# Seven-product FFN blocks: partial sums accumulated in PSUM, gate and up halves interleaved, and the weight loader's look-ahead reworked

A Trainium2 kernel in Tile, reviewed for correctness before it was run.

## The reference

~~~python
import math
import jax, jax.numpy as jnp
from jax import lax
import numpy as np
D_MODEL = 1024
BATCH = 1
SEQ = 512
DEPTH = 2
HEAD_DIM = 64
ATTN_Q_HEADS = D_MODEL // (2 * HEAD_DIM)
ATTN_KV_HEADS = max(1, ATTN_Q_HEADS // 4)
RET_HEADS = D_MODEL // (2 * HEAD_DIM)
ATTN_WIDTH = ATTN_Q_HEADS * HEAD_DIM
KV_WIDTH = ATTN_KV_HEADS * HEAD_DIM
RET_WIDTH = RET_HEADS * HEAD_DIM
MIX_WIDTH = ATTN_WIDTH + RET_WIDTH
IN_SPLITS = (ATTN_WIDTH,
             ATTN_WIDTH + KV_WIDTH,
             ATTN_WIDTH + 2 * KV_WIDTH,
             ATTN_WIDTH + 2 * KV_WIDTH + RET_WIDTH,
             ATTN_WIDTH + 2 * KV_WIDTH + 2 * RET_WIDTH,
             ATTN_WIDTH + 2 * KV_WIDTH + 3 * RET_WIDTH)
IN_WIDTH = ATTN_WIDTH + 2 * KV_WIDTH + 4 * RET_WIDTH
WINDOW = 128
ATTN_BLOCK = 128
RET_CHUNK = 128
ROPE_THETA = 10000.0
RET_THETA = 10000.0
D_FF = ((8 * D_MODEL // 3 + 127) // 128) * 128
LN_EPS = 1e-5
GN_EPS = 1e-6
DEEPNORM_ALPHA = (2 * DEPTH) ** 0.25
DEEPNORM_BETA = (8 * DEPTH) ** -0.25
kernel_name = "hybrid_swa_sink_retention_macaron_deepnorm"
def layer_norm(x, g, b):
    xf = x.astype(jnp.float32)
    mu = jnp.mean(xf, axis=-1, keepdims=True)
    var = jnp.mean(jnp.square(xf - mu), axis=-1, keepdims=True)
    return ((xf - mu) * lax.rsqrt(var + LN_EPS)).astype(x.dtype) * g + b
def swiglu_ffn(x, w_gu, w_down):
    a, u = jnp.split(x @ w_gu, 2, axis=-1)
    return (jax.nn.silu(a) * u) @ w_down
def rope_tables(seq):
    pos = jnp.arange(seq, dtype=jnp.float32)
    inv_freq = ROPE_THETA ** (-jnp.arange(0, HEAD_DIM, 2, dtype=jnp.float32) / HEAD_DIM)
    ang = pos[:, None] * inv_freq[None, :]
    return jnp.cos(ang), jnp.sin(ang)
def retention_rotation_tables(seq):
    pos = jnp.arange(seq, dtype=jnp.float32)
    ang_freq = 1.0 / (RET_THETA ** jnp.linspace(0.0, 1.0, HEAD_DIM // 2, dtype=jnp.float32))
    ang = pos[:, None] * ang_freq[None, :]
    return jnp.cos(ang), jnp.sin(ang)
def apply_rope(x, cos, sin):
    c = cos[:, None, :].astype(x.dtype)
    s = sin[:, None, :].astype(x.dtype)
    x1, x2 = jnp.split(x, 2, axis=-1)
    return jnp.concatenate([x1 * c - x2 * s, x2 * c + x1 * s], axis=-1)
def apply_pair_rotation(x, cos, sin):
    c = cos[:, None, :].astype(x.dtype)
    s = sin[:, None, :].astype(x.dtype)
    xe = x[..., 0::2]
    xo = x[..., 1::2]
    return jnp.stack([xe * c - xo * s, xo * c + xe * s], axis=-1).reshape(x.shape)
def sliding_window_sink_attention(q, k, v, sinks):
    B, S, Hq, D = q.shape
    Hkv = k.shape[2]
    G = Hq // Hkv
    C = ATTN_BLOCK
    N = S // C
    qb = (q * (HEAD_DIM ** -0.5)).reshape(B, N, C, Hkv, G, D)
    def with_prev_block(t):
        tb = t.reshape(B, N, C, Hkv, D)
        prev = jnp.pad(tb, ((0, 0), (1, 0), (0, 0), (0, 0), (0, 0)))[:, :-1]
        return jnp.concatenate([prev, tb], axis=2)
    kk = with_prev_block(k)
    vv = with_prev_block(v)
    s = jnp.einsum('bnqhgd,bnkhd->bnhgqk', qb, kk).astype(jnp.float32)
    q_idx = jnp.arange(C)[:, None]
    k_rel = jnp.arange(2 * C)[None, :] - C
    rel = q_idx - k_rel
    band = (rel >= 0) & (rel < WINDOW)
    valid = (jnp.arange(N)[:, None] * C + k_rel) >= 0
    mask = band[None, :, :] & valid[:, None, :]
    s = jnp.where(mask[None, :, None, None, :, :], s, -jnp.inf)
    sink = sinks.astype(jnp.float32).reshape(Hkv, G)[None, None, :, :, None, None]
    m = jnp.maximum(jnp.max(s, axis=-1, keepdims=True), sink)
    p = jnp.exp(s - m)
    denom = jnp.sum(p, axis=-1, keepdims=True) + jnp.exp(sink - m)
    o = jnp.einsum('bnhgqk,bnkhd->bnqhgd', (p / denom).astype(v.dtype), vv)
    return o.reshape(B, S, Hq * D)
def multiscale_retention(q, k, v, gate):
    B, S, H, D = q.shape
    C = RET_CHUNK
    N = S // C
    log_gamma = jnp.log1p(-jnp.exp2(-5.0 - jnp.arange(H, dtype=jnp.float32)))
    idx = jnp.arange(C, dtype=jnp.float32)
    diff = idx[:, None] - idx[None, :]
    decay = jnp.where(diff[None] >= 0,
                      jnp.exp(jnp.maximum(diff, 0.0)[None] * log_gamma[:, None, None]), 0.0)
    w_k = jnp.exp((C - 1.0 - idx)[None, :] * log_gamma[:, None])
    w_q = jnp.exp((idx + 1.0)[None, :] * log_gamma[:, None])
    g_chunk = jnp.exp(C * log_gamma)
    qc = q.reshape(B, N, C, H, D)
    kc = k.reshape(B, N, C, H, D)
    vc = v.reshape(B, N, C, H, D)
    scores = jnp.einsum('bnihd,bnjhd->bnhij', qc, kc) * decay
    intra = jnp.einsum('bnhij,bnjhe->bnihe', scores, vc)
    kv = jnp.einsum('bnjhd,hj,bnjhe->bnhde', kc, w_k, vc)
    def step(state, kv_n):
        return state * g_chunk[None, :, None, None] + kv_n, state
    init = jnp.zeros((B, H, D, D), dtype=kv.dtype)
    _, states = lax.scan(step, init, jnp.moveaxis(kv, 1, 0))
    states = jnp.moveaxis(states, 0, 1)
    cross = jnp.einsum('bnihd,hi,bnhde->bnihe', qc, w_q, states)
    o = (intra + cross).reshape(B, S, H, D).astype(jnp.float32)
    mu = jnp.mean(o, axis=-1, keepdims=True)
    var = jnp.mean(jnp.square(o - mu), axis=-1, keepdims=True)
    o = ((o - mu) * lax.rsqrt(var + GN_EPS)).reshape(B, S, H * D).astype(gate.dtype)
    return jax.nn.silu(gate) * o
def hybrid_mixer(x, w_in, w_out, sinks, rope_cos, rope_sin, ret_cos, ret_sin):
    B, S, _ = x.shape
    h = x @ w_in
    qa, ka, va, qr, kr, vr, gr = jnp.split(h, IN_SPLITS, axis=-1)
    qa = apply_rope(qa.reshape(B, S, ATTN_Q_HEADS, HEAD_DIM), rope_cos, rope_sin)
    ka = apply_rope(ka.reshape(B, S, ATTN_KV_HEADS, HEAD_DIM), rope_cos, rope_sin)
    va = va.reshape(B, S, ATTN_KV_HEADS, HEAD_DIM)
    y_attn = sliding_window_sink_attention(qa, ka, va, sinks)
    qr = apply_pair_rotation(qr.reshape(B, S, RET_HEADS, HEAD_DIM), ret_cos, ret_sin)
    kr = apply_pair_rotation(kr.reshape(B, S, RET_HEADS, HEAD_DIM), ret_cos, ret_sin) * (HEAD_DIM ** -0.5)
    y_ret = multiscale_retention(qr, kr, vr.reshape(B, S, RET_HEADS, HEAD_DIM), gr)
    return jnp.concatenate([y_attn, y_ret], axis=-1) @ w_out
def setup_inputs(seed: int = 0) -> dict:
    key = jax.random.key(seed)
    ks = jax.random.split(key, 16)
    f32 = jnp.float32
    x = jax.random.normal(ks[0], (BATCH, SEQ, D_MODEL), f32)
    col_scale = jnp.concatenate([
        jnp.ones((ATTN_WIDTH + KV_WIDTH,), f32),
        jnp.full((KV_WIDTH,), DEEPNORM_BETA, f32),
        jnp.ones((2 * RET_WIDTH,), f32),
        jnp.full((RET_WIDTH,), DEEPNORM_BETA, f32),
        jnp.ones((RET_WIDTH,), f32)])
    w_in = jax.random.normal(ks[1], (DEPTH, D_MODEL, IN_WIDTH), f32) * (D_MODEL ** -0.5) * col_scale
    w_out = jax.random.normal(ks[2], (DEPTH, MIX_WIDTH, D_MODEL), f32) * (MIX_WIDTH ** -0.5) * DEEPNORM_BETA
    attn_sinks = 0.5 * jax.random.normal(ks[3], (DEPTH, ATTN_Q_HEADS), f32)
    ffn1_w_gu = jax.random.normal(ks[4], (DEPTH, D_MODEL, 2 * D_FF), f32) * (D_MODEL ** -0.5) * DEEPNORM_BETA
    ffn1_w_down = jax.random.normal(ks[5], (DEPTH, D_FF, D_MODEL), f32) * (D_FF ** -0.5) * DEEPNORM_BETA
    ffn2_w_gu = jax.random.normal(ks[6], (DEPTH, D_MODEL, 2 * D_FF), f32) * (D_MODEL ** -0.5) * DEEPNORM_BETA
    ffn2_w_down = jax.random.normal(ks[7], (DEPTH, D_FF, D_MODEL), f32) * (D_FF ** -0.5) * DEEPNORM_BETA
    ln1_g = 1.0 + 0.02 * jax.random.normal(ks[8], (DEPTH, D_MODEL), f32)
    ln1_b = 0.02 * jax.random.normal(ks[9], (DEPTH, D_MODEL), f32)
    ln2_g = 1.0 + 0.02 * jax.random.normal(ks[10], (DEPTH, D_MODEL), f32)
    ln2_b = 0.02 * jax.random.normal(ks[11], (DEPTH, D_MODEL), f32)
    ln3_g = 1.0 + 0.02 * jax.random.normal(ks[12], (DEPTH, D_MODEL), f32)
    ln3_b = 0.02 * jax.random.normal(ks[13], (DEPTH, D_MODEL), f32)
    return {"x": x, "w_in": w_in, "w_out": w_out, "attn_sinks": attn_sinks,
            "ffn1_w_gu": ffn1_w_gu, "ffn1_w_down": ffn1_w_down,
            "ffn2_w_gu": ffn2_w_gu, "ffn2_w_down": ffn2_w_down,
            "ln1_g": ln1_g, "ln1_b": ln1_b, "ln2_g": ln2_g, "ln2_b": ln2_b,
            "ln3_g": ln3_g, "ln3_b": ln3_b}
def reference(x, w_in, w_out, attn_sinks, ffn1_w_gu, ffn1_w_down, ffn2_w_gu, ffn2_w_down,
              ln1_g, ln1_b, ln2_g, ln2_b, ln3_g, ln3_b):
    S = x.shape[1]
    rope_cos, rope_sin = rope_tables(S)
    ret_cos, ret_sin = retention_rotation_tables(S)
    for l in range(DEPTH):
        x = layer_norm(DEEPNORM_ALPHA * x + 0.5 * swiglu_ffn(x, ffn1_w_gu[l], ffn1_w_down[l]),
                       ln1_g[l], ln1_b[l])
        x = layer_norm(DEEPNORM_ALPHA * x + hybrid_mixer(x, w_in[l], w_out[l], attn_sinks[l],
                                                         rope_cos, rope_sin, ret_cos, ret_sin),
                       ln2_g[l], ln2_b[l])
        x = layer_norm(DEEPNORM_ALPHA * x + 0.5 * swiglu_ffn(x, ffn2_w_gu[l], ffn2_w_down[l]),
                       ln3_g[l], ln3_b[l])
    return x
_drawn_inputs = setup_inputs
def setup_inputs(seed=0):
    import zlib
    import numpy as np
    out = dict(_drawn_inputs(seed))
    spreads = {}
    factors = {}
    for name, (base, spread) in spreads.items():
        noise = np.random.default_rng([zlib.crc32(name.encode()), seed]).standard_normal(out[name].shape)
        drawn = base * np.exp(spread * noise) if base else spread * noise
        out[name] = __import__('jax').numpy.asarray(drawn.astype(out[name].dtype))
    for name, factor in factors.items():
        out[name] = (out[name] * factor).astype(out[name].dtype)
    return out
~~~

## The kernel before

This version passed the check below.

Parts that the change does not touch are left out, as marked.

~~~python
import math
from contextlib import ExitStack
import concourse.bass as bass
from concourse import mybir
from concourse.masks import make_identity
F32 = mybir.dt.float32
F32R = mybir.dt.float32r
AF = mybir.ActivationFunctionType
ALU = mybir.AluOpType
AX = mybir.AxisListType
PSUM = bass.MemoryType.PSUM
DEPTH = 2
SEQ = 512
D = 1024
DFF = 2816
P = 128
KC = D // P
NFP = DFF // 256
NF = DFF // P
NT = SEQ // P
HD = 64
ALPHA = (2 * DEPTH) ** 0.25
LN_EPS = 1e-5
GN_EPS = 1e-6
SCALE = HD ** -0.5
TAIL = 4
SEVEN = (2, 3, 4, 5, 6, 7, 8, 9, 10)
UBUFS = 6
LOOK = 6
DELAY = (4, 3, 9, 9)
QA, KA, VA, QR, KR, VR, GR = 0, 512, 640, 768, 1280, 1792, 2304
NOSYNC = mybir.DependencyInfo(mybir.DependencyClass.NoSync, mybir.DependencyReason.DATA)
class Weights:
    def __init__(self, T, items):
        self.T, self.items = T, items
        self.emitted = self.taken = self.out = 0
        self.ready = []
        self.raws, self.nraw = {}, 0
    def pump(self, most=None):
        while self.emitted < len(self.items) and self.emitted < self.taken + LOOK:
            if most is not None and self.emitted >= most:
                return
            raw, load, pool, cut = self.items[self.emitted]
            if pool is None and self.out >= UBUFS:
                return
            self.load(raw, load)
            if pool is None:
                self.out += 1
                hi, lo = self.T.units()
            else:
                hi, lo = pool()
            self.ready.append(cut(self.raws[raw], hi, lo))
            self.emitted += 1
            for r2, l2, _, _ in self.items[self.emitted :]:
                if r2 != raw:
                    self.load(r2, l2)
                    break
    def load(self, raw, fn):
        if raw not in self.raws:
            self.raws[raw] = fn()
    def take(self):
        self.out += 1
        return self.T.units()
    def get(self):
        self.pump()
        self.taken += 1
        return self.ready.pop(0)
    def done(self, n=1):
        self.out -= n
        self.pump()
class Trunk:
    def __init__(self, tc, ctx):
        self.tc, self.nc = tc, tc.nc
        self.n = 0
        self.now = 0
        self.pin = True
        self.tasks = []
        self.later = []
        nc = self.nc
        self.base = ctx.enter_context(tc.tile_pool(name="base", bufs=1))
        self.rawp = ctx.enter_context(tc.tile_pool(name="rawp", bufs=2))
        self.unit = ctx.enter_context(tc.tile_pool(name="unit", bufs=UBUFS))
        self.small = ctx.enter_context(tc.tile_pool(name="small", bufs=4))
        self.psum = ctx.enter_context(tc.tile_pool(name="psum", bufs=8, space=PSUM))
        self.ident = self.base.tile([P, P], F32, name="ident")
        make_identity(nc, self.ident)
        self.mhalf = self.base.tile([P, 8], F32, name="mhalf")
        nc.vector.memset(self.mhalf, -0.5)
        self.xh = self.base.tile([P, KC, SEQ], F32R, name="xh")
        self.xl = self.base.tile([P, KC, SEQ], F32R, name="xl")
        self.Y = self.base.tile([P, NT, D], F32, name="Y")
    def spawn(self, gen, delay=0):
        task = [self.now + delay, gen]
        self.tasks.append(task)
        return task
    def run(self, task):
        w = next(task[1], None)
        if w is None:
            self.tasks.remove(task)
            return False
        task[0] = self.now + w
        return True
    def step(self):
        self.now += 1
        for task in list(self.tasks):
            while task in self.tasks and task[0] <= self.now:
                self.run(task)
    def finish(self, tasks):
        for task in tasks:
            while task in self.tasks:
                self.run(task)
    def nm(self, s):
        self.n += 1
        return f"{s}_{self.n}"
    def ps(self):
        return self.psum.tile([P, 512], F32, tag="ps", name=self.nm("ps"))
    def raw(self):
        return self.rawp.tile([P, 2048], F32, tag="raw", name=self.nm("raw"))
    def units(self, pool=None, tag="u", bufs=None):
        pool = pool or self.unit
        kw = {} if bufs is None else {"bufs": bufs}
        hi = pool.tile([P, 1024], F32R, tag=tag + "h", name=self.nm("uh"), **kw)
        lo = pool.tile([P, 1024], F32R, tag=tag + "l", name=self.nm("ul"), **kw)
        return hi, lo
    def split(self, hi, lo, src):
        a = self.nc.scalar.copy(hi, src)
        b = self.nc.vector.tensor_sub(lo, src, hi.bitcast(F32))
        if self.pin:
            self.tc.keep_in_program_order(a)
            self.tc.keep_in_program_order(b)
    def mm3(self, out, a, b, start, stop):
        (ah, al), (bh, bl) = a, b
        mm = self.nc.tensor.matmul
        mm(out, ah, bh, start=start, stop=False)
        mm(out, ah, bl, start=False, stop=False)
        mm(out, al, bh, start=False, stop=stop)
    def chain(self, ins, prev):
        if prev is not None:
            self.tc.add_manual_dep(ins.ins, prev.ins.name, NOSYNC, reason="bank order")
        return ins
    def cols_item(self, w, c0, key):
        def load():
            v = self.raw().rearrange("p (k c) -> p k c", k=KC)
            src = w[:, c0 : c0 + 256].rearrange("(k p) c -> p k c", p=P)
            if self.later is not None:
                self.later.append(lambda: self.nc.sync.dma_start(v[:, :, P:], src[:, :, P:]))
                for k0 in range(0, KC, KC // (1 if self.later[1:] else 2)):
                    k1 = k0 + KC // (1 if self.later[1:] else 2)
                    self.nc.sync.dma_start(v[:, k0:k1, :P], src[:, k0:k1, :P])
            else:
                self.nc.sync.dma_start(v, src)
            return v
        def cut(c):
            def go(v, hi, lo):
                hv, lv = (t.rearrange("p (k c) -> p k c", k=KC) for t in (hi, lo))
                src, h = v[:, :, c * P : (c + 1) * P], KC // 2
                if self.later is not None:
                    self.split(hv[:, :h], lv[:, :h], src[:, :h])
                    self.rest = lambda: self.split(hv[:, h:], lv[:, h:], src[:, h:])
                else:
                    self.split(hv, lv, src)
                return hv, lv
            return go
        return [(key, load, None, cut(c)) for c in range(2)]
    def pair_item(self, w, c0, key):
        load = self.cols_item(w, c0, key)[0][1]
        def cut(c):
            def go(v, hi, lo):
                r = v[:, :, c * P : (c + 1) * P].rearrange("p k (h i e) -> p k h i e", h=2, e=2)
                h5, l5 = (t.rearrange("p (k h e i) -> p k h e i", k=KC, h=2, e=2) for t in (hi, lo))
                for e in range(2):
                    self.split(h5[:, :, :, e, :], l5[:, :, :, e, :], r[:, :, :, :, e])
                return [t.rearrange("p (k c) -> p k c", k=KC) for t in (hi, lo)]
            return go
        return [(key, load, None, cut(c)) for c in range(2)]
    def heads_item(self, w, cp, key):
        def load():
            v = self.raw().rearrange("p (k v e) -> p k v e", k=KC, v=2)
            for kv in range(2):
                c0 = QA + kv * 256 + cp * P
                self.nc.sync.dma_start(v[:, :, kv, :], w[:, c0 : c0 + P].rearrange("(k p) c -> p k c", p=P))
            return v
        def cut(c):
            def go(v, hi, lo):
                h4, l4 = (t.rearrange("p (k v e) -> p k v e", k=KC, v=2) for t in (hi, lo))
                self.split(h4, l4, v[:, :, :, c * HD : (c + 1) * HD])
                return [t.rearrange("p (k c) -> p k c", k=KC) for t in (hi, lo)]
            return go
        return [(key, load, None, cut(c)) for c in range(2)]
    def wide_item(self, w, c0, kh, key):
        def load():
            v = self.raw().rearrange("p (k c) -> p k c", k=4)
            self.nc.sync.dma_start(v, w[kh * 512 : (kh + 1) * 512, c0 : c0 + 512].rearrange("(k p) c -> p k c", p=P))
            return v
        def cut(j):
            def go(v, hi, lo):
                hv, lv = (t.rearrange("p (k c) -> p k c", k=2) for t in (hi, lo))
                self.split(hv, lv, v[:, 2 * j : 2 * j + 2, :])
                return hv, lv
            return go
        return [(key, load, None, cut(j)) for j in range(2)]
    def rows_item(self, w, r0, key, pools, heads=False):
        def load():
            v = self.raw().rearrange("p (c n) -> p c n", c=2)
            if heads:
                for kv in range(2):
                    q0 = kv * 256 + r0 // 2
                    self.nc.sync.dma_start(v[kv * HD : (kv + 1) * HD],
                                           w[q0 : q0 + P, :].rearrange("(c p) n -> p c n", p=HD))
            else:
                self.nc.sync.dma_start(v, w[r0 : r0 + 256, :].rearrange("(c p) n -> p c n", p=P))
            return v
        def cut(c):
            def go(v, hi, lo):
                self.split(hi, lo, v[:, c, :])
                return hi, lo
            return go
        return [(key, load, pools[c], cut(c)) for c in range(2)]
    def seven_items(self, a, u):
        sums = {}
        def blocks(v):
            h = KC // 2
            return v[:, :h, :P], v[:, h:, :P], v[:, :h, P:], v[:, h:, P:]
        def wide(t):
            return t.rearrange("p (k c) -> p k c", k=KC)
        def first(v, hi, lo):
            hv, lv = wide(hi), wide(lo)
            self.split(hv, lv, v[:, :, :P])
            return hv, lv
        def s12(q):
            def go(v, hi, lo):
                s = sums[q] = self.gpool.tile([P, 4, KC // 2, P], F32, tag="S", name=self.nm("S"), bufs=2)
                a11, a12, a21, a22 = blocks(v)
                self.nc.vector.tensor_add(s[:, 0], a21, a22)
                self.nc.vector.tensor_sub(s[:, 1], s[:, 0], a11)
                hv, lv = wide(hi), wide(lo)
                self.split(hv, lv, s[:, 0:2].rearrange("p s k c -> p (s k) c"))
                return hv, lv
            return go
        def s34(q):
            def go(v, hi, lo):
                s = sums[q]
                a11, a12, a21, a22 = blocks(v)
                self.nc.vector.tensor_sub(s[:, 2], a11, a21)
                self.nc.vector.tensor_sub(s[:, 3], a12, s[:, 1])
                hv, lv = wide(hi), wide(lo)
                self.split(hv, lv, s[:, 2:4].rearrange("p s k c -> p (s k) c"))
                return hv, lv
            return go
        def last(v, hi, lo):
            hv, lv = wide(hi), wide(lo)
            for i, r in enumerate((self.W.raws[a[0][0]], v)):
                ks = slice(i * (KC // 2), (i + 1) * (KC // 2))
                self.split(hv[:, ks], lv[:, ks], blocks(r)[3])
            return hv, lv
        (ka, la, _, _), (ku, lu, _, _) = a[0], u[0]
        return [(ka, la, None, first), (ka, la, None, s12(0)), (ka, la, None, s34(0)), (ku, lu, None, last),
                (ku, lu, None, first), (ku, lu, None, s12(1)), (ku, lu, None, s34(1))]
    def ffn_items(self, gu, down, key):
        items = []
        for fp in range(NFP):
            a = self.cols_item(gu, fp * 256, (key, "a", fp))
            u = self.cols_item(gu, DFF + fp * 256, (key, "u", fp))
            if fp == 0:
                items += [a[0], u[0], a[1], u[1]]
            else:
                items += self.seven_items(a, u) if fp in SEVEN else a + u
        for fp in range(NFP):
            late = [self.tail_units if fp * 2 + c >= NF - TAIL else None for c in range(2)]
            items += self.rows_item(down, fp * 256, (key, "d", fp), late)
        return items
    def mix_items(self, w_in, w_out, key):
        items = self.cols_item(w_in, KA, (key, "kv"))
        for cp in range(2):
            items += self.heads_item(w_in, cp, (key, "q", cp))
        for kh in range(2):
            items += self.wide_item(w_in, VR, kh, (key, "vr", kh))
        for pp in range(2):
            k = self.pair_item(w_in, KR + pp * 256, (key, "kr", pp))
            q = self.pair_item(w_in, QR + pp * 256, (key, "qr", pp))
            items += k + q
        for kh in range(2):
            items += self.wide_item(w_in, GR, kh, (key, "gr", kh))
        for j in range(4):
            items += self.rows_item(w_out, j * 256, (key, "o", j), [self.out_units if j < 2 else None] * 2, j < 2)
        return items
    def proj(self, out, u, t0, t1):
        hv, lv = u
        for k in range(KC):
            self.mm3(out, (hv[:, k, :], lv[:, k, :]),
                     (self.xh[:, k, t0:t1], self.xl[:, k, t0:t1]), k == 0, k == KC - 1)
            if k == KC - 1 or (k == KC // 2 - 1 and t1 - t0 == SEQ):
                yield
    def projs(self, *args):
        for _ in self.proj(*args):
            self.step()
    def proj_tok(self, out, us, t):
        ts = slice(t * P, (t + 1) * P)
        for k in range(KC):
            hv, lv = us[k // 2]
            self.mm3(out, (self.xh[:, k, ts], self.xl[:, k, ts]), (hv[:, k % 2, :], lv[:, k % 2, :]),
                     k == 0, k == KC - 1)
            if k % 4 == 3:
                self.step()
    def warm(self, n):
        b = self.ps()
        for _ in range(n):
            self.nc.tensor.matmul(b[:, :P], self.ident, self.ident, start=True, stop=True)
    def to_xT(self, src, t, c0, dst=None):
        nc = self.nc
        xh, xl = dst or (self.xh, self.xl)
        b = self.ps()
        for c in range(4):
            nc.tensor.transpose(b[:, c * P : (c + 1) * P], src[:, c * P : (c + 1) * P], self.ident)
        bv = b.rearrange("p (c t) -> p c t", c=4)
        ts = slice(t * P, (t + 1) * P)
        self.split(xh[:, c0 : c0 + 4, ts], xl[:, c0 : c0 + 4, ts], bv)
    def y_to_xT(self, t):
        self.to_xT(self.Y[:, t, :512], t, 0)
        self.to_xT(self.Y[:, t, 512:], t, 4)
        yield 0
    def load_ln(self, pool, g, b, tag="ln"):
        gb = pool.tile([P, 2, D], F32, tag=tag, name=self.nm("ln"))
# ... lines 324 to 326 left out
    def norm(self, t, halves, gb, out=None, delay=4):
# ... lines 328 to 330 left out
        st = self.small.tile([P, 2, 6], F32, tag="st", name=self.nm("st"))
        for h in range(2):
            hs = slice(h * 512, (h + 1) * 512)
            nc.vector.scalar_tensor_tensor(out=y[:, hs], in0=y[:, hs], scalar=ALPHA, in1=halves[h],
                                           op0=ALU.mult, op1=ALU.add)
            nc.vector.bn_stats(out=st[:, h, :], in_=y[:, hs])
        mv = self.small.tile([P, 2], F32, tag="mv", name=self.nm("mv"))
        nc.vector.bn_aggr(out=mv, in_=st)
        ve = self.small.tile([P, 1], F32, tag="ve", name=self.nm("ve"))
        nc.vector.tensor_scalar_add(ve, mv[:, 1:2], LN_EPS)
        rs = self.small.tile([P, 1], F32, tag="rs", name=self.nm("rs"))
        nc.gpsimd.tensor_tensor(out=rs, in0=ve, in1=self.mhalf[:, 0:1], op=ALU.pow)
        nc.vector.scalar_tensor_tensor(out=y, in0=y, scalar=mv[:, 0:1], in1=g, op0=ALU.subtract, op1=ALU.mult)
        parts = [slice(0, D)] if out is None else [slice(0, 512), slice(512, D)]
        for hs in parts:
            nc.vector.scalar_tensor_tensor(out=y[:, hs], in0=y[:, hs], scalar=rs, in1=b[:, hs],
                                           op0=ALU.mult, op1=ALU.add)
            if out is not None:
                nc.sync.dma_start(out[t * P : (t + 1) * P, hs], y[:, hs])
        if out is None:
            self.pend.append(self.spawn(self.y_to_xT(t), delay))
    def tail_units(self):
        return self.units(self.fpool, "tl", TAIL)
    def ffn(self, g, b, out=None):
        nc, tc, W = self.nc, self.tc, self.W
        with ExitStack() as ctx:
            hpool = ctx.enter_context(tc.tile_pool(name=self.nm("ffnh"), bufs=1))
            gctx = ExitStack()
            gp = self.gpool = gctx.enter_context(tc.tile_pool(name=self.nm("ffng"), bufs=1))
            hT = hpool.tile([P, NF, SEQ], F32, name=self.nm("hT"))
            H = KC // 2
            Th = gp.tile([P, 4, H, 256], F32R, name=self.nm("Th"))
            Tl = gp.tile([P, 4, H, 256], F32R, name=self.nm("Tl"))
            def sums_of_x():
                x = hT[:, NF - KC :, :]
                B = [[x[:, i * H : (i + 1) * H, j * 256 : (j + 1) * 256] for j in range(2)] for i in range(2)]
                for i in range(2):
                    ks = slice(i * H, (i + 1) * H)
                    for j in range(2):
                        ts = slice(j * 256, (j + 1) * 256)
                        nc.vector.tensor_add(B[i][j], self.xh[:, ks, ts].bitcast(F32), self.xl[:, ks, ts].bitcast(F32))
                        yield 1
                for i, (dst, p_, q_) in enumerate(((B[0][0], B[0][1], B[0][0]), (B[0][1], B[1][1], B[0][1]),
                                                   (B[1][1], B[1][1], B[0][0]), (B[1][0], B[1][0], B[1][1]))):
                    nc.vector.tensor_sub(dst, p_, q_)
                    self.split(Th[:, i], Tl[:, i], dst)
                    yield 1
            def product(out, u, ui, b):
                for k in range(H):
                    self.mm3(out, (u[0][:, ui * H + k, :], u[1][:, ui * H + k, :]),
                             (b[0][:, k, :], b[1][:, k, :]), k == 0, k == H - 1)
            def xb(i, j):
                return [v[:, i * H : (i + 1) * H, j * 256 : (j + 1) * 256] for v in (self.xh, self.xl)]
            def tb(i):
                return Th[:, i], Tl[:, i]
            T1, T3, T2, T4 = (tb(i) for i in range(4))
            def seven(u0, getu, q, u22):
                w, x, y, z = (self.ps() for _ in range(4))
                lo, hi = slice(0, 256), slice(256, 512)
                C = gp.tile([P, 5, 256], F32, tag="C", name=self.nm("C"), bufs=2)
                p1 = gp.tile([P, 256], F32, tag="p1", name=self.nm("p1"), bufs=2)
                t = gp.tile([P, 512], F32, tag="t2", name=self.nm("t2"), bufs=2)
                two = lambda v: v.rearrange("p (b c) -> p b c", b=2)
                product(w[:, lo], u0, 0, xb(0, 0))
                nc.scalar.copy(p1, w[:, lo])
                product(x[:, hi], u0, 1, xb(1, 0))
                W.done()
                self.step()
                us = getu()
                product(y[:, lo], us, 0, T1)
                product(x[:, lo], us, 1, T2)
                W.done()
                self.step()
                nc.vector.tensor_add(C[:, 0:2], p1[:, None, :].to_broadcast([P, 2, 256]), two(x))
                us = getu()
                product(y[:, hi], us, 0, T3)
                nc.vector.tensor_add(two(t), C[:, 0:1, :].to_broadcast([P, 2, 256]), two(y))
                product(z[:, lo], us, 1, xb(1, 1))
                W.done()
                self.step()
                nc.vector.tensor_add(C[:, 4], t[:, hi], y[:, lo])
                u22 = u22 or getu()
                product(z[:, hi], u22, q, T4)
                self.step()
                nc.vector.tensor_add(C[:, 2:4], two(t), two(z))
                return C[:, 1:5].rearrange("p b c -> p (b c)"), u22
            def glu7(fp):
                a, u22 = seven(W.get(), W.get, 0, None)
                nc.scalar.activation(a, a, AF.Silu)
                u, _ = seven(W.get(), W.get, 1, u22)
                W.done()
                nc.vector.scalar_tensor_tensor(out=hT[:, 2 * fp : 2 * fp + 2, :].rearrange("p f t -> p (f t)"), in0=u,
                                               scalar=0.5, in1=a, op0=ALU.mult, op1=ALU.mult)
            def gate(f, a, u, t0, t1):
                sa = gp.tile([P, 512], F32, tag="t2", name=self.nm("t2"), bufs=2)
                nc.scalar.activation(sa[:, : t1 - t0], a[:, : t1 - t0], AF.Silu)
                nc.vector.scalar_tensor_tensor(out=hT[:, f, t0:t1], in0=u[:, : t1 - t0], scalar=0.5,
                                               in1=sa[:, : t1 - t0], op0=ALU.mult, op1=ALU.mult)
            def glu(au, f, t0, t1):
                a, u = self.ps(), self.ps()
                self.projs(a[:, : t1 - t0], au[0], t0, t1)
                self.projs(u[:, : t1 - t0], au[1], t0, t1)
                gate(f, a, u, t0, t1)
            for fp in range(NFP):
                if fp == 0:
                    us = [W.get() for _ in range(6)]
                    self.pin = False
                    au = [us[0:2], us[2:4]]
                    self.finish(self.pend[:2])
                    more = []
                    for t0 in (0, 256):
                        for c in range(2):
                            glu(au[c], c, t0, t0 + 256)
                            if t0:
                                W.done(2)
                        self.finish(self.pend[2:])
                        if not t0:
                            xs = self.spawn(sums_of_x(), 1)
                        self.pend = []
                        more.append(self.ps())
                        self.projs(more[-1][:, :256], us[4], t0, t0 + 256)
                    W.done()
                    continue
                if fp == 1:
                    a1, u0 = us[5], W.get()
                    for i in range(2):
                        t0 = i * 256
                        u = self.ps()
                        self.projs(u[:, :256], u0, t0, t0 + 256)
                        gate(2, more[i], u, t0, t0 + 256)
                    W.done()
                    u1 = W.get()
                    glu((a1, u1), 3, 0, SEQ)
                    W.done(2)
                    continue
                if fp == NFP - 1:
                    early = W.take()
                    hv = [v.rearrange("p (f t) -> p f t", f=2) for v in early]
                    self.split(hv[0], hv[1], hT[:, 0:2, :])
                if fp in SEVEN:
                    self.finish([xs])
                    glu7(fp)
                    continue
                a0, a1, u0 = W.get(), W.get(), W.get()
                glu((a0, u0), fp * 2, 0, SEQ)
                W.done(2)
                u1 = W.get()
                glu((a1, u1), fp * 2 + 1, 0, SEQ)
                W.done(2)
            gctx.close()
            pool = self.fpool = ctx.enter_context(tc.tile_pool(name=self.nm("ffnd"), bufs=1))
            acc = [[self.ps() for _ in range(2)] for _ in range(NT)]
            def halves():
                for f in range(2):
                    yield hv[0][:, f, :], hv[1][:, f, :]
                for f in range(2, NF):
                    hh = pool.tile([P, 512], F32R, tag="hh", name=self.nm("hh"), bufs=TAIL)
                    hl = pool.tile([P, 512], F32R, tag="hl", name=self.nm("hl"), bufs=TAIL)
                    self.split(hh, hl, hT[:, f, :])
                    yield hh, hl
            def down(f, u, h, t, q):
                ts = slice(t * P, (t + 1) * P)
                hs = slice(q * 512, (q + 1) * 512)
                self.mm3(acc[t][q], (h[0][:, ts], h[1][:, ts]), (u[0][:, hs], u[1][:, hs]), f == 0, f == NF - 1)
            split = halves()
            ahead = [next(split), next(split)]
            for f in range(NF - TAIL):
                if f == NF // 3:
                    gb = self.load_ln(pool, g, b)
                u, h = W.get(), ahead.pop(0)
                ahead.append(next(split))
                for t in range(NT):
                    for q in range(2):
                        down(f, u, h, t, q)
                    if t % 2:
                        self.step()
                W.done(2 if f == 1 else 1)
            ahead += list(split)
            us = [W.get() for _ in range(TAIL)]
            self.pend = []
            for t in range(NT):
                for q in range(2):
                    for i in range(TAIL):
                        down(NF - TAIL + i, us[i], ahead[i], t, q)
                    self.step()
                self.norm(t, acc[t], gb, out, DELAY[t])
    def big(self, shape, dt=F32):
        return self.mpool.tile(shape, dt, tag="t4k", name=self.nm("b"), bufs=8)
    def out_units(self):
        return self.big([P, 1024], F32R), self.big([P, 1024], F32R)
    def tmp(self, tag, bufs, dt=F32):
        return self.cpool.tile([P, 512], dt, tag=tag, name=self.nm(tag), bufs=bufs)
    def mixer(self, sinks, cst, g, b):
        nc, tc, W = self.nc, self.tc, self.W
        with ExitStack() as ctx:
            cp = self.cpool = ctx.enter_context(tc.tile_pool(name=self.nm("mixc"), bufs=1))
            pool = self.mpool = ctx.enter_context(tc.tile_pool(name=self.nm("mix"), bufs=1))
            self.c = {}
            c = self.c
            def const(name, tag=None):
                ap = cst[name]
                c[name] = cp.tile(list(ap.shape), F32, tag=tag or name, name=self.nm(name))
# ... lines 533 to 537 left out
            sk = c["sk"] = cp.tile([P, 8], F32, name=self.nm("sk"))
            nc.sync.dma_start(sk, sinks.partition_broadcast(P))
            c["nsk"] = cp.tile([P, 8], F32, name=self.nm("nsk"))
# ... lines 541 to 543 left out
            va = self.va = cp.tile([P, NT, P], F32, name=self.nm("va"))
            self.qT = [[self.big([P, 2, SEQ], F32R) for _ in range(2)] for _ in range(2)]
            self.O = pool.tile([P, NT, 512], F32, name=self.nm("O"))
            yah = pool.tile([P, 4, SEQ], F32R, name=self.nm("yah"))
            yal = pool.tile([P, 4, SEQ], F32R, name=self.nm("yal"))
            self.ya = (yah, yal)
            vr = self.vr = pool.tile([P, NT, 512], F32, tag="vr", name=self.nm("vr"))
            def emit_T(kind, u, t0, t1):
                n = t1 - t0
                b_ = self.ps()
                self.projs(b_[:, :n], u, t0, t1)
                C, S = c["ropeC"][:, t0:t1], c["ropeS"][:, t0:t1]
                if kind == "v":
                    nc.scalar.copy(vaT[:, t0:t1], b_[:, :n])
                    return
                r_ = self.tmp("rr", 10)
                self.rotate(r_[:, :n], b_, C, S, n)
                if kind == "k":
                    hi, lo = (x[:, t0:t1] for x in self.kT)
                else:
                    hi, lo = (x[:, kind % 2, t0:t1] for x in self.qT[kind // 2])
                self.split(hi, lo, r_[:, :n])
            first = [(kind, W.get()) for kind in ("k", "v", 0, 1, 2)]
            self.finish(self.pend[:2])
            for kind, u in first:
                if kind in (1, 2):
                    self.finish([self.pend[1 + kind]])
                emit_T(kind, u, 0, 256)
            self.pend = []
            for kind, u in first:
                emit_T(kind, u, 256, SEQ)
                W.done()
            emit_T(3, W.get(), 0, SEQ)
            W.done()
            const("retC", "cos")
            const("retS", "sin")
            b_ = self.ps()
            for n in range(NT):
                nc.tensor.transpose(b_[:, n * P : (n + 1) * P], vaT[:, n * P : (n + 1) * P], self.ident)
            nc.scalar.copy(va, b_.rearrange("p (n c) -> p n c", n=NT))
            att, ret = [], []
            us = [W.get() for _ in range(4)]
            for t in range(NT):
                acc = self.ps()
                self.proj_tok(acc, us, t)
                if t == 0:
                    for n in range(NT):
                        att.append(self.spawn(self.attention(n), 5 * n))
                nc.scalar.copy(vr[:, t, :], acc)
            W.done(4)
            for pp in range(2):
                kq = [[None, None], [None, None]]
                for i in range(2):
                    for cc in range(2):
                        b_ = self.ps()
                        self.projs(b_, W.get(), 0, SEQ)
                        W.done()
                        dst = self.tmp("qk", 6)
                        self.rotate(dst, b_, c["retC"], c["retS"], SEQ)
                        kq[cc][i] = dst
                        if i:
                            ret.append(self.spawn(self.retention(pp * 2 + cc, kq[cc][1], kq[cc][0]), 3))
            us = [W.get() for _ in range(4)]
            gates = []
            for t in range(NT):
                acc = self.ps()
                self.proj_tok(acc, us, t)
                sg = self.tmp("rr", 10)
                nc.scalar.activation(sg, acc, AF.Silu)
                gates.append(sg)
                if t == 2:
                    self.finish(att)
            W.done(4)
            def gated(t):
                nc.vector.tensor_mul(gates[t], gates[t], self.O[:, t, :])
                yield 1
                self.to_xT(gates[t], t, 0)
            wo = [W.get() for _ in range(8)]
            self.pend = []
            accs = {}
            def half(t, part):
                ts = slice(t * P, (t + 1) * P)
                if part == 0:
                    accs[t] = [self.ps() for _ in range(2)]
                yh, yl = (self.xh, self.xl) if part else self.ya
                for cc in range(4):
                    j = part * 4 + cc
                    for h in range(2):
                        hs = slice(h * 512, (h + 1) * 512)
                        self.mm3(accs[t][h], (yh[:, cc, ts], yl[:, cc, ts]), (wo[j][0][:, hs], wo[j][1][:, hs]),
                                 j == 0, j == 7)
                    if cc % 2:
                        self.step()
                if part:
                    self.norm(t, accs[t], gb)
# ... lines 639 to 643 left out
            for t in range(NT):
                self.finish([gd[t]])
                half(t, 1)
                if t + 2 < NT:
                    half(t + 2, 0)
            W.done(4)
    def rotate(self, dst, src, C, S, n):
        nc = self.nc
        sw = self.tmp("sw", 2)
        for q in range(4):
            o = q ^ 1
            nc.scalar.copy(sw[q * 32 : q * 32 + 32, :n], src[o * 32 : o * 32 + 32, :n])
        nc.vector.tensor_mul(dst, src[:, :n], C)
        nc.gpsimd.tensor_mul(sw[:, :n], sw[:, :n], S)
        nc.vector.tensor_add(dst, dst, sw[:, :n])
    def attention(self, n):
# ... lines 660 to 663 left out
        nb = nk // P
        ns = slice(n * P, (n + 1) * P)
        mm = nc.tensor.matmul
        s = [self.big([P, 4, 2 * P]) for _ in range(2)]
        for c2 in range(2):
            sb = [self.ps().rearrange("p (c k) -> p c k", c=2) for _ in range(2)]
            q, k = self.qT[c2], self.kT
            for cc in range(2):
# ... lines 672 to 678 left out
        for kv in range(2):
            hs = slice(kv * 4, kv * 4 + 4)
            den = self.small.tile([P, 4], F32, tag="den", name=self.nm("den"))
            m = self.small.tile([P, 4], F32, tag="m", name=self.nm("m"))
            nc.vector.tensor_reduce(out=m, in_=s[kv][:, :, :nk], op=ALU.max, axis=AX.X)
            nc.vector.scalar_tensor_tensor(out=m, in0=m, scalar=-SCALE, in1=c["nsk"][:, hs], op0=ALU.mult, op1=ALU.min)
            es = self.small.tile([P, 4], F32, tag="es", name=self.nm("es"))
# ... lines 686 to 711 left out
    def retention(self, p, qT, kT):
# ... lines 713 to 716 left out
        ST = []
# ... lines 718 to 764 left out
        G = 2 * NT
# ... lines 766 to 769 left out
        mu = self.small.tile([P, G], F32, tag="gmu", name=self.nm("gmu"))
# ... lines 771 to 776 left out
        var = self.small.tile([P, G], F32, tag="gvar", name=self.nm("gvar"))
# ... lines 778 to 783 left out
def build(tc, x, w_in, w_out, sinks, f1gu, f1d, f2gu, f2d, l1g, l1b, l2g, l2b, l3g, l3b, cst, out):
    with ExitStack() as ctx:
        T = Trunk(tc, ctx)
# ... lines 787 to 846 left out
_INS = ['x', 'w_in', 'w_out', 'attn_sinks', 'ffn1_w_gu', 'ffn1_w_down', 'ffn2_w_gu', 'ffn2_w_down',
        'ln1_g', 'ln1_b', 'ln2_g', 'ln2_b', 'ln3_g', 'ln3_b']
_OUTS = [((1, SEQ, D), 'float32')]
def kernel(**inputs):
# ... lines 851 to 857 left out
    for name in _INS:
        a = _np.ascontiguousarray(inputs[name])
        arrays[f"in_{name}_dram"] = a
        args.append(nc.dram_tensor(f"in_{name}_dram", a.shape, _mybir.dt.from_np(a.dtype), kind="ExternalInput").ap())
    for name, a in tables().items():
        arrays[f"c_{name}_dram"] = a
        cst[name] = nc.dram_tensor(f"c_{name}_dram", a.shape, _mybir.dt.from_np(a.dtype), kind="ExternalInput").ap()
    out = nc.dram_tensor("out_0_dram", _OUTS[0][0], F32, kind="ExternalOutput").ap()
# ... lines 866 to 870 left out
~~~

## The change

The seven-product (Winograd) form of the gate and up projections now keeps its running sums in PSUM: later products accumulate onto the bank that already holds the earlier ones, so fewer vector adds and temporaries are needed. Gate and up are walked together, so that one engine's evacuation can hide behind the other half's matmuls. The weight items are reordered to match, all four weight sums are formed in one step so that the raw tile is freed early, and the loader prefetches whenever fewer than two raw tiles are still needed.

~~~diff
--- before.py
+++ after.py
@@ -34,28 +34,33 @@
     def __init__(self, T, items):
         self.T, self.items = T, items
         self.emitted = self.taken = self.out = 0
         self.ready = []
-        self.raws, self.nraw = {}, 0
+        self.raws = {}
+        self.last = {raw: i for i, (raw, _, _, _) in enumerate(items)}
     def pump(self, most=None):
         while self.emitted < len(self.items) and self.emitted < self.taken + LOOK:
             if most is not None and self.emitted >= most:
                 return
             raw, load, pool, cut = self.items[self.emitted]
             if pool is None and self.out >= UBUFS:
                 return
-            self.load(raw, load)
+            if raw is not None:
+                self.load(raw, load)
             if pool is None:
                 self.out += 1
                 hi, lo = self.T.units()
             else:
                 hi, lo = pool()
-            self.ready.append(cut(self.raws[raw], hi, lo))
+            self.ready.append(cut(self.raws.get(raw), hi, lo))
             self.emitted += 1
+            held = sum(self.last[r] >= self.emitted for r in self.raws)
             for r2, l2, _, _ in self.items[self.emitted :]:
-                if r2 != raw:
+                if held == 2:
+                    break
+                if r2 is not None and r2 not in self.raws:
                     self.load(r2, l2)
-                    break
+                    held += 1
     def load(self, raw, fn):
         if raw not in self.raws:
             self.raws[raw] = fn()
     def take(self):
@@ -127,14 +132,14 @@
         b = self.nc.vector.tensor_sub(lo, src, hi.bitcast(F32))
         if self.pin:
             self.tc.keep_in_program_order(a)
             self.tc.keep_in_program_order(b)
-    def mm3(self, out, a, b, start, stop):
+    def mm3(self, out, a, b, start, stop, **kw):
         (ah, al), (bh, bl) = a, b
         mm = self.nc.tensor.matmul
-        mm(out, ah, bh, start=start, stop=False)
-        mm(out, ah, bl, start=False, stop=False)
-        mm(out, al, bh, start=False, stop=stop)
+        mm(out, ah, bh, start=start, stop=False, **kw)
+        mm(out, ah, bl, start=False, stop=False, **kw)
+        mm(out, al, bh, start=False, stop=stop, **kw)
     def chain(self, ins, prev):
         if prev is not None:
             self.tc.add_manual_dep(ins.ins, prev.ins.name, NOSYNC, reason="bank order")
         return ins
@@ -234,18 +239,16 @@
                 self.nc.vector.tensor_add(s[:, 0], a21, a22)
                 self.nc.vector.tensor_sub(s[:, 1], s[:, 0], a11)
                 hv, lv = wide(hi), wide(lo)
                 self.split(hv, lv, s[:, 0:2].rearrange("p s k c -> p (s k) c"))
+                self.nc.vector.tensor_sub(s[:, 2], a11, a21)
+                self.nc.vector.tensor_sub(s[:, 3], a12, s[:, 1])
                 return hv, lv
             return go
         def s34(q):
             def go(v, hi, lo):
-                s = sums[q]
-                a11, a12, a21, a22 = blocks(v)
-                self.nc.vector.tensor_sub(s[:, 2], a11, a21)
-                self.nc.vector.tensor_sub(s[:, 3], a12, s[:, 1])
                 hv, lv = wide(hi), wide(lo)
-                self.split(hv, lv, s[:, 2:4].rearrange("p s k c -> p (s k) c"))
+                self.split(hv, lv, sums[q][:, 2:4].rearrange("p s k c -> p (s k) c"))
                 return hv, lv
             return go
         def last(v, hi, lo):
             hv, lv = wide(hi), wide(lo)
@@ -253,10 +256,10 @@
                 ks = slice(i * (KC // 2), (i + 1) * (KC // 2))
                 self.split(hv[:, ks], lv[:, ks], blocks(r)[3])
             return hv, lv
         (ka, la, _, _), (ku, lu, _, _) = a[0], u[0]
-        return [(ka, la, None, first), (ka, la, None, s12(0)), (ka, la, None, s34(0)), (ku, lu, None, last),
-                (ku, lu, None, first), (ku, lu, None, s12(1)), (ku, lu, None, s34(1))]
+        return [(ka, la, None, first), (ku, lu, None, first), (ka, la, None, s12(0)), (ku, lu, None, last),
+                (ku, lu, None, s12(1)), (None, None, None, s34(0)), (None, None, None, s34(1))]
     def ffn_items(self, gu, down, key):
         items = []
         for fp in range(NFP):
             a = self.cols_item(gu, fp * 256, (key, "a", fp))
@@ -374,56 +377,63 @@
                                                    (B[1][1], B[1][1], B[0][0]), (B[1][0], B[1][0], B[1][1]))):
                     nc.vector.tensor_sub(dst, p_, q_)
                     self.split(Th[:, i], Tl[:, i], dst)
                     yield 1
-            def product(out, u, ui, b):
+            def product(out, u, ui, b, new=True):
                 for k in range(H):
-                    self.mm3(out, (u[0][:, ui * H + k, :], u[1][:, ui * H + k, :]),
-                             (b[0][:, k, :], b[1][:, k, :]), k == 0, k == H - 1)
+                    self.mm3(out[:, :256], (u[0][:, ui * H + k, :], u[1][:, ui * H + k, :]),
+                             (b[0][:, k, :], b[1][:, k, :]), new and k == 0, k == H - 1, skip_group_check=True)
             def xb(i, j):
                 return [v[:, i * H : (i + 1) * H, j * 256 : (j + 1) * 256] for v in (self.xh, self.xl)]
             def tb(i):
                 return Th[:, i], Tl[:, i]
             T1, T3, T2, T4 = (tb(i) for i in range(4))
-            def seven(u0, getu, q, u22):
-                w, x, y, z = (self.ps() for _ in range(4))
-                lo, hi = slice(0, 256), slice(256, 512)
-                C = gp.tile([P, 5, 256], F32, tag="C", name=self.nm("C"), bufs=2)
-                p1 = gp.tile([P, 256], F32, tag="p1", name=self.nm("p1"), bufs=2)
-                t = gp.tile([P, 512], F32, tag="t2", name=self.nm("t2"), bufs=2)
-                two = lambda v: v.rearrange("p (b c) -> p b c", b=2)
-                product(w[:, lo], u0, 0, xb(0, 0))
-                nc.scalar.copy(p1, w[:, lo])
-                product(x[:, hi], u0, 1, xb(1, 0))
+            def glu7(fp):
+                A, B, C, Q = [], [], [], []
+                for m in range(2):
+                    A.append(self.ps())
+                    B.append(self.ps())
+                    Q.append(gp.tile([P, 3, 256], F32, tag="Q", name=self.nm("Q"), bufs=4))
+                    u = W.get()
+                    product(A[m], u, 0, xb(0, 0))
+                    nc.scalar.copy(Q[m][:, 0], A[m][:, :256])
+                    product(B[m], u, 1, xb(1, 0))
+                    W.done()
+                    self.step()
+                    nc.vector.tensor_add(Q[m][:, 0], Q[m][:, 0], B[m][:, :256])
+                us = W.get()
+                u22 = W.get()
+                for m in range(2):
+                    C.append(self.ps())
+                    u = W.get() if m else us
+                    product(A[m], u, 1, T2, False)
+                    nc.scalar.copy(Q[m][:, 1], A[m][:, :256])
+                    product(C[m], u, 0, T1)
+                    nc.scalar.copy(Q[m][:, 2], C[m][:, :256])
+                    W.done()
+                    self.step()
+                for m in range(2):
+                    u = W.get()
+                    product(A[m], u, 0, T3, False)
+                    nc.vector.tensor_add(Q[m][:, 2], Q[m][:, 2], A[m][:, :256])
+                    product(C[m], u, 1, xb(1, 1), False)
+                    W.done()
+                    self.step()
+                    nc.vector.tensor_add(Q[m][:, 1], Q[m][:, 1], C[m][:, :256])
+                    if m == 0:
+                        nc.scalar.activation(Q[0], Q[0], AF.Silu)
+                s21 = gp.tile([P, 256], F32, tag="s21", name=self.nm("s21"), bufs=2)
+                product(A[0], u22, 0, T4, False)
+                nc.scalar.activation(s21, A[0][:, :256], AF.Silu)
+                product(A[1], u22, 1, T4, False)
                 W.done()
                 self.step()
-                us = getu()
-                product(y[:, lo], us, 0, T1)
-                product(x[:, lo], us, 1, T2)
-                W.done()
-                self.step()
-                nc.vector.tensor_add(C[:, 0:2], p1[:, None, :].to_broadcast([P, 2, 256]), two(x))
-                us = getu()
-                product(y[:, hi], us, 0, T3)
-                nc.vector.tensor_add(two(t), C[:, 0:1, :].to_broadcast([P, 2, 256]), two(y))
-                product(z[:, lo], us, 1, xb(1, 1))
-                W.done()
-                self.step()
-                nc.vector.tensor_add(C[:, 4], t[:, hi], y[:, lo])
-                u22 = u22 or getu()
-                product(z[:, hi], u22, q, T4)
-                self.step()
-                nc.vector.tensor_add(C[:, 2:4], two(t), two(z))
-                return C[:, 1:5].rearrange("p b c -> p (b c)"), u22
-            def glu7(fp):
-                a, u22 = seven(W.get(), W.get, 0, None)
-                nc.scalar.activation(a, a, AF.Silu)
-                u, _ = seven(W.get(), W.get, 1, u22)
-                W.done()
-                nc.vector.scalar_tensor_tensor(out=hT[:, 2 * fp : 2 * fp + 2, :].rearrange("p f t -> p (f t)"), in0=u,
-                                               scalar=0.5, in1=a, op0=ALU.mult, op1=ALU.mult)
+                f0, f1 = hT[:, 2 * fp, :].rearrange("p (b t) -> p b t", b=2), hT[:, 2 * fp + 1, :]
+                for out, p_, q_ in ((f0, Q[1][:, 0:2], Q[0][:, 0:2]), (f1[:, 256:], Q[1][:, 2], Q[0][:, 2]),
+                                    (f1[:, :256], A[1][:, :256], s21)):
+                    nc.vector.scalar_tensor_tensor(out=out, in0=p_, scalar=0.5, in1=q_, op0=ALU.mult, op1=ALU.mult)
             def gate(f, a, u, t0, t1):
-                sa = gp.tile([P, 512], F32, tag="t2", name=self.nm("t2"), bufs=2)
+                sa = gp.tile([P, 768], F32, tag="Q", name=self.nm("Q"), bufs=4)
                 nc.scalar.activation(sa[:, : t1 - t0], a[:, : t1 - t0], AF.Silu)
                 nc.vector.scalar_tensor_tensor(out=hT[:, f, t0:t1], in0=u[:, : t1 - t0], scalar=0.5,
                                                in1=sa[:, : t1 - t0], op0=ALU.mult, op1=ALU.mult)
             def glu(au, f, t0, t1):
~~~

## The check

The check is the build for the chip, then a run in the instruction-level simulator with its race detector on. The run must end, and the outputs must be finite and agree with the reference within bounds. The ways it can end:

A. it passes
B. a data race: two accesses to the same memory (SBUF, PSUM or DRAM) that nothing orders, a PSUM bank conflict among them
C. a semaphore race: a wait that different increments can meet, or an increment or clear that is not ordered with a wait and can change what the wait sees
D. deadlock or hang: instructions wait on each other for ever, whether the build finds the cycle, the simulator stops, or the run times out
E. NaN or inf turns up in an output or on the way
F. wrong values: finite, but they differ from the reference by more than the check allows
G. a read of memory that was never written or still holds another tile's data, or an access out of bounds
H. the build refuses the kernel: no space, an operand or instruction that the hardware rules do not allow, or a check of the builder such as low-precision accumulation
I. the chip stops the program with an error

## The review, before the run

**Algebra.** `s12` gives S1=a21+a22, S2=S1−a11, S3=a11−a21, S4=a12−S2. `sums_of_x` gives T1=B12−B11, T3=B22−B12, T2=B22−T1, T4=B21−T2.
- Bank `A[m]` holds P1, then +S2·T2 (U2), then +S3·T3 (U3), then +a22·T4, which is C21.
- `Q[m][:, 0]` is P1+a12·B21 = C11.
- `Q[m][:, 1]` is U2 plus bank `C[m]` (S1·T1+S4·B22) = C12.
- `Q[m][:, 2]` is S1·T1+U3 = C22.
- Signs and `ui` indices match the unit layouts. In `last`, half 0 is gate a22 and half 1 is up a22, matching `u22, 0` and `u22, 1`.
- The stores fit: `f0` takes C11 and C12, `f1[:, 256:]` takes C22, `f1[:, :256]` takes C21.

**PSUM bits.** The first product in each of `A`, `B` and `C` has `start` at k=0, and later ones pass `new=False`. Each bank carries one running sum over the same 256 columns. The Trainium skill's "PSUM — Partial Sum Buffer" says a stop flag leaves the written bits set and that a synchronised mid-group read is allowed, so resuming after `stop` adds. `skip_group_check=True` is on every product, so a group checker has nothing to refuse. Columns 256 to 511 are never read.

**Bank ordering.** `nc.scalar.copy(Q[m][:, 1], A[m][:, :256])` is traced between two matmuls on the same tile, so Tile orders RAW and WAR. `A`, `B` and `C` are separate banks. Six of eight are used per `glu7`; the next call's tiles wait only on earlier code. No task that takes PSUM is live here, since `pend` is emptied at fp 0.

**Unit counts.** `glu7` makes 7 gets in the order first(a), first(u), s12(0), last, s12(1), s34(0), s34(1), which is the item order. There are 2+2+2+1=7 dones, and the consumer holds at most two units. At fp 10, `W.take()` can make 7 outstanding on 6 slots, as before. After two dones `out` is 5 and s34(1) is emitted, so `ready` never runs dry.

**Raw tiles, the least trusted place.** `self.last[ka]` is s12(0), index base+2, yet `last` at base+3 also reads `self.W.raws[a[0][0]]`. After s12(0), `held` is 1 and the next fp's raw load is issued while a reader of raw a is still to come.
- The third raw tile has no slot until raw a is released, and release depends on all accessors, including `last`. The data are therefore not overwritten.
- Nothing that `last` needs follows that load on the sync queue: both its raws are loaded, and its unit slot depends on matmuls already traced.
- The split is on the scalar and vector engines and the waiting DMA is on the sync queue, so the split runs ahead of the waiting DMA. There is no cycle, only a later start. The old code's seventh unit at fp 10 already relied on such a forward release.

**`held == 2` as an equality.** A value of 3 would load everything. No item list has three raws live: fp 0 is a,u,a,u; seven-blocks are a,u,a,u,u,None,None; the others run in sequence. At startup, after items 0 and 1, the loads match the old ones. `None` never enters `raws`, and `.get(None)` feeds `s34`, which ignores `v`.

**S tiles.** There are two buffers. The next fp's s12(0) waits for this fp's s34(0) split, which is traced earlier. S3 and S4 are written before any s34 reads them.

**Q, s21 and space.** `Q[0]` is fully written before the in-place Silu. `gate` shares tag Q at the same 3 KiB. Q×4 plus s21×2 is 14 KiB, against 16 KiB for the removed C, p1 and t2.

**Operands.** Each vector op has at most one PSUM input, and shapes match. `out` inside `glu7` is local and does not disturb the `ffn` argument. `nraw` has no visible user.

**Numerics.** The products and 3-pass splits are unchanged, and the sums stay in fp32.

Chances: A 89%, B 1%, C 1%, D 3%, E 1%, F 2%, G 1%, H 2%, I 0%.
Forecast: A

## The result

The version passed the check. It also gave the right result on a Trainium2 chip.

## Which parts matter

Each of these was run through the same check:

- the change without its part at lines 378 to 425 (from `def product(out, u, ui, b):`) of the kernel before: gave wrong values ("output 0 (1, 512, 1024): relative error 2.682e-01 (under 2e-2 is asked for); farthest at (0, 393, 474): -0.9026004076004028 for 0.48067495226860046")

## Why

**Order of units against order of use.** The new list is `first(a)`, `first(u)`, `s12(0)`, `last`, `s12(1)`, `s34(0)`, `s34(1)`. The new `glu7` makes seven gets in that order:
- one per trip of the first `m` loop;
- `us = W.get()` and `u22 = W.get()`;
- `u = W.get() if m else us`;
- one per trip of the third loop.

The one run with a part left out decides this. With the consumer at lines 378 to 425 put back, the version gave wrong values, relative error 2.682e-01. Read against the lists, the old `seven` takes its second unit for S1 and S2. Under the new order that unit is the up half's a11 and a12. Every unit it reads has been written and has the same shape, so the numbers stay finite and nothing else complains.

**Running sums in PSUM.** `A[m]` is opened once, by `product(A[m], u, 0, xb(0, 0))`, and continued with `new` False for T2, T3 and T4. The flag `new and k == 0` keeps `start` off those later products. All of them use `out[:, :256]` of one bank, and no other group shares that bank. The Trainium skill's "PSUM — Partial Sum Buffer" says that the last-matmul flag has no effect on the written bits, and that reads by the other engines do not change them. A product after a finished group therefore adds. A `start` on a continued product would overwrite the sum held so far and give finite wrong values (not run).

**Reads between products.** `nc.scalar.copy(Q[m][:, 1], A[m][:, :256])` must see U2 and not U3. It is written after the T2 product and before the T3 product on the same tile, so Tile orders it on both sides. The same holds for the read of P1 and the add of U3 into `Q[m][:, 2]`; the Silu into `s21` comes after the last product on its tile.

**The raw look-ahead.** `self.last` for raw a is the index of `s12(0)`, yet `last` also reads it through `self.W.raws[a[0][0]]`.
- The waiter comes first in code order: the next block's load, issued in `pump` just after `s12(0)` is cut.
- The accessor that frees the holder comes after it: the split in `last`, which reads raw a.

The load waits for the release of raw a, which waits for every accessor, so no byte is lost. There is no cycle. Both raws that `last` reads were loaded earlier, and its unit slot is freed by matmuls already traced. Had raw u been loaded behind the waiting tile, `last` would need a tile queued behind its own release, and the kernel could stall (not run).

**Early release of raw u.** S3 and S4 are now formed inside `s12`, so raw u has no reader after `s12(1)`. The `s34` items carry `None` as raw and never touch `v`. Leaving the two subtractions in `s34` would have called `blocks(None)` and failed while the kernel was being built (not run).

**Unit slots.** At `fp == NFP - 1` six units may be out and `W.take()` makes seven. After the first two `W.done()` calls the count is 5, so `s34(1)` is emitted before it is needed.

**What is not settled.** No run isolates the PSUM accumulation, the loader rule or `skip_group_check=True`. Whether the builder would refuse the kernel without that keyword is not shown. The speed of the new form is not shown either.

## On a chip

A simulator pass alone leaves open whether real PSUM keeps adding after a stop flag and a read in between; the skill's PSUM page says that it does, for the stop flag from a measurement on trn2. The result states that this version also gave the right result on a Trainium2 chip, so that is settled for this kernel. Nothing shown covers its timing.

## The review in hindsight

The review forecast A and was right. Two steps decided it: matching the seven gets to the new item order, and showing that only the first product in each bank has `start` while the later ones pass `new=False`. It also found the real oddity, that `self.last` misses the read of raw a in `last`, and closed it by the release rule and by the order of the loads.

It called the raw tiles the least trusted place, which no run tests, and gave the get order one sentence. The one run with a part left out shows that order to be load-bearing: the old consumer on the new list ends cleanly with wrong values.

The claim "No item list has three raws live" rests on the item lists that the review wrote out: when a raw's first item comes up, at most one earlier raw still has an item to come. The loader does not enforce this, since `held == 2` would miss a count of 3.

## What to carry to other kernels

When a change reorders a list of prepared operands, write the list beside the sequence of gets and match them one by one. With equal shapes a mismatch can run to the end and show only as wrong numbers, as it did in the run with a part left out. When partial sums are kept in a PSUM bank, check that only the first matmul of a sum has the start flag, that no other group opens with a start flag in that bank and quadrant while the sum is still to be continued, and that each read in the middle is ordered against the products before and after it. When a loader decides from a table of last uses, look for readers that the table does not list.
